# Hybrid block: gated recurrent cells, pooling, memory attention, output projection

A Trainium2 kernel in Tile, and a series of changes to it. Each change is traced through the code, then its result is given.

The kernel handles the sequence in two halves of two 512-token blocks, forming each `Quad` projection from seven products listed in `TOK_ORDER` or `CH_ORDER`. TensorE accumulates into eight PSUM banks (four under `mm`, two each under `aux` and `pt`), with most fp32 operands split into high and low F32R parts that `mm3` multiplies; VectorE and ScalarE evacuate the results, and GpSimd helps to combine operands in SBUF. The split inputs live in 28 single-buffer slots `x0` to `x27`, which the memory key and value preparation also uses at the start. Side work is queued with `later` and released by `tick`, twice per product in `run_tok`. Data dependencies, slot releases and the matmuls marked by `tc.keep_in_program_order` (pinned) set the order.

## The inputs

The reference program's inputs, by name, type and shape:

~~~text
x: float32 [1, 2048, 1024]
mem: float32 [1, 256, 1024]
norm_g: float32 [1, 1024]
w_in: float32 [1, 1024, 4616]
b_gates: float32 [1, 8]
conv_w: float32 [1, 4, 1024]
conv_b: float32 [1, 1024]
mlstm_norm_g: float32 [1, 512]
pool_w: float32 [1, 4, 128, 128]
pool_scale: float32 [1, 512]
mem_norm_g: float32 [1, 1024]
w_mem_kv: float32 [1, 1024, 1024]
w_out: float32 [1, 1536, 1024]
final_norm_g: float32 [1024]
~~~

## The kernel

This version passes the check below. Parts that the changes do not touch are left out, as marked.

~~~python
import math
from contextlib import ExitStack
import numpy as np
import concourse.bacc as bacc
import concourse.bass as bass
import concourse.tile as tile
from concourse import mybir
from concourse.bass_utils import run_bass_kernel_spmd
from concourse.masks import make_identity
F32 = mybir.dt.float32
F32R = mybir.dt.float32r
AF = mybir.ActivationFunctionType
ALU = mybir.AluOpType
AX = mybir.AxisListType
P = 128
SEQ = 2048
D = 1024
KD = D // P
NB = 4
BW = SEQ // NB
NT = SEQ // P
H = 4
GW = 512
NMEM = 256
MT = NMEM // P
KO = 3 * GW // P
WINS = (2, 4, 8, 16)
EPS = 1e-6
BIG = 1e30
SC = 1.0 / math.sqrt(P)
HL = 15
C_NG, C_MG, C_CW, C_CB, C_OG, C_RAT, NCOL = 0, 8, 16, 48, 56, 64, 128
FORMS = ("A11", "S2", "A12", "S1", "S3", "S4", "A22")
CH_ORDER = (("A11", "B11", "P", True), ("S2", "T2", "U", True), ("A12", "B21", "P", False),
            ("S1", "T1", "V", True), ("S3", "T3", "W", True), ("S4", "B22", "V", False), ("A22", "N4", "W", False))
TOK_ORDER = (("A11", "B11", "P", True), ("A12", "B21", "P", False), ("S2", "T2", "U", True),
             ("S1", "T1", "V", True), ("S3", "T3", "W", True), ("S4", "B22", "V", False), ("A22", "N4", "W", False))
def hybrid_block(tc, xT, xn, memT, wch, wuT, wtok, wgt, wkm, wvm, wo, pw, cols, bg, gf, out):
    nc = tc.nc
    V, A, G, T = nc.vector, nc.scalar, nc.gpsimd, nc.tensor
    dma = nc.sync.dma_start
    dma_out = nc.scalar.dma_start
    NC_ = NT * H
    def r32(t):
        return t.bitcast(F32)
    now = [0]
    due = []
    def later(n, fn):
        due.append((now[0] + n, fn))
    def tick():
        now[0] += 1
        ready = [f for t, f in due if t <= now[0]]
        due[:] = [(t, f) for t, f in due if t > now[0]]
        for f in ready:
            f()
    def flush():
        while due:
            tick()
    def pool(name, bufs=1, side="left"):
        cm = tc.tile_pool(name=name, bufs=bufs, side=side, reuse_waits="tile")
        return cm, cm.__enter__()
    def close(cm):
        cm.__exit__(None, None, None)
    with ExitStack() as outer:
        cp = outer.enter_context(tc.tile_pool(name="cp", bufs=1))
        dp = outer.enter_context(tc.tile_pool(name="dp", bufs=1, space=bass.MemoryType.DRAM))
        ps = outer.enter_context(tc.tile_pool(name="ps", bufs=2, space=bass.MemoryType.PSUM))
        def const(shape, name, dtype=F32):
            return cp.tile(shape, dtype, name=name, tag=name)
        def bank(shape, tag):
            return ps.tile(list(shape), F32, name=tag, tag=tag, bufs={"mm": 4}.get(tag, 2))
# ... lines 72 to 88 left out
        d_qk = [dp.tile([P, 4, 8, P], F32, name=f"d_qk{b}", tag=f"d_qk{b}") for b in range(NB)]
        d_y = [dp.tile([P, 4, 8, P], F32, name=f"d_y{b}", tag=f"d_y{b}") for b in range(NB)]
        d_tok = [dp.tile([4, P, 3 * GW], F32, name=f"d_t{b}", tag=f"d_t{b}") for b in range(NB)]
        d_a = dp.tile([NC_, P], F32, name="d_a", tag="d_a")
        d_e = dp.tile([NC_, P], F32, name="d_e", tag="d_e")
        d_km = dp.tile([P, 2, H, NMEM], F32, name="d_km", tag="d_km")
        d_vm = dp.tile([P, 2, MT, GW], F32, name="d_vm", tag="d_vm")
# ... lines 96 to 106 left out
        def misc(shape, name, dtype=F32, tag=None, bufs=None):
            return pools["m"].tile(shape, dtype, name=name, tag=tag or name, bufs=bufs)
        def ev(name, dtype=F32, shape=(P, BW), tag=None):
            tag = tag or (name if name in ("s1", "u2") else "e")
            return ep.tile(list(shape), dtype, name=name, tag=tag, bufs=1 if tag == "e" else 2)
        def small(shape, name):
            return pools["m"].tile(shape, F32, name=name, tag="s" + "_".join(map(str, shape)), bufs=4)
        def xslot(i, shape, name, dtype=F32):
            return xp.tile(shape, dtype, name=name, tag=f"x{i}")
        def mm3(po, ah, al, bh, bl, first, last, pin=False):
            ins = T.matmul(po, ah, bh, start=first, stop=False, skip_group_check=True)
            if pin:
                tc.keep_in_program_order(ins)
            T.matmul(po, ah, bl, start=False, stop=False, skip_group_check=True)
            T.matmul(po, al, bh, start=False, stop=last, skip_group_check=True)
        def rsqrt_mean(dst, src, w, n):
            ms = small([P, 16], "ms")
            V.tensor_scalar(ms[:, :w], src, 1.0 / n, EPS, ALU.mult, ALU.add)
            G.tensor_tensor(dst, ms[:, :w], mhalf[:, :w], ALU.pow)
        def bcast(src_cols, w):
            dg = ev("dg", shape=(P, 4, P), tag="u2")
            for i in range(w):
                V.tensor_scalar(dg[:, i], ident, src_cols[:, i:i + 1], None, ALU.mult)
            pb = bank([P, 4, P], "aux")
            tc.keep_in_program_order(T.matmul(pb[:, :w], ones, dg[:, :w], start=True, stop=True))
            return pb[:, :w].rearrange("p a b -> p (a b)")
        xf = {}
        rbs = {}
        def make_y(s):
            return [[[misc([P, BW], f"y{i}{h}{k}") for k in range(4)] for h in range(2)] for i in range(2)]
        def load_y_raw(s, y, i, h):
            b = 2 * s + i
            for k in range(4):
                dma(y[i][h][k], xT[4 * h + k, :, b * BW:(b + 1) * BW])
        def scale_y(s, y, i, halves=(0, 1)):
            b = 2 * s + i
            if 0 in halves:
                rbs[b] = bcast(rt[:, 4 * b:4 * b + 4], 4)
            rb = rbs[b]
            for h in halves:
                for k in range(4):
                    g = col[:, C_NG + 4 * h + k:C_NG + 4 * h + k + 1]
                    V.scalar_tensor_tensor(y[i][h][k], y[i][h][k], g, rb, ALU.mult, ALU.mult)
        def x_split(f, srcs):
            fi = FORMS.index(f)
            xf[f] = []
            for k in range(4):
                t = xp.tile([P, 2, BW], F32R, name=f"x{f}_{k}", tag=f"x{4 * fi + k}")
                A.activation(t[:, 0], srcs[k], AF.Copy)
                V.tensor_tensor(t[:, 1], srcs[k], r32(t[:, 0]), ALU.subtract)
                xf[f].append(t)
        def x_steps(y):
            (a, b_), (c, d) = y
            e = [misc([P, BW], f"ye{k}") for k in range(4)]
            def each(eng, out, x0, x1, op):
                for k in range(4):
                    eng.tensor_tensor(out[k], x0[k], x1[k], op)
            return {
                "A11": lambda: x_split("A11", a),
                "A12": lambda: x_split("A12", b_),
                "pre": lambda: each(G, e, c, d, ALU.add),
                "S2": lambda: (each(V, c, a, c, ALU.subtract), each(V, a, e, a, ALU.subtract), x_split("S2", a)),
                "S1": lambda: x_split("S1", e),
                "S3": lambda: x_split("S3", c),
                "S4": lambda: (each(G, b_, b_, a, ALU.subtract), x_split("S4", b_)),
                "A22": lambda: x_split("A22", d),
            }
        NWF, NWR = 8, 4
        cache = {}
        class Quad:
            def __init__(self, kind, s, i):
                self.kind, self.s, self.i = kind, s, i
                self.tok = kind == "tok"
                self.order = TOK_ORDER if self.tok else CH_ORDER
                self.cost = 2 if self.tok else 1
                self.forms = {}
                self.held = {}
                self.raw = {}
                self.kept = not (self.tok and i == 0)
            def load(self, cols_=(0, 1)):
                if self.s and self.kept:
                    return
                B = self.raw
                if self.tok:
                    for j in range(2):
                        for h in range(2):
                            if f"B{h + 1}{j + 1}" in B or j not in cols_:
                                continue
                            t = wb.tile([P, 4, 256], F32, name="wr", tag="wr", bufs=4)
# ... lines 196 to 200 left out
                for j, ch in enumerate(js):
                    if ch is None:
                        u = wb.tile([P, D], F32, name="wr", tag="wr", bufs=4)
                        dma(u, wuT[i])
                        pwr = wb.tile([P, P], F32, name="pwr", tag="pwr")
                        dma(pwr, pw[:, i])
                    t = wb.tile([P, KD, P], F32, name="wr", tag="wr", bufs=4)
# ... lines 208 to 217 left out
            def views(self, f, out):
                if self.tok:
                    self.forms[f] = [(out[k // 2][:, 0, k % 2], out[k // 2][:, 1, k % 2]) for k in range(4)]
                else:
                    self.forms[f] = [(out[0][:, 0, k], out[0][:, 1, k]) for k in range(4)]
            def slot(self, f):
                tag = "wf" if room["wf"] else "wr"
                room[tag] -= 1
                self.held.setdefault(f, []).append(tag)
                return wb.tile([P, 2, 2, 256] if self.tok else [P, 2, 4, P], F32R, name="wf", tag=tag, bufs={"wf": NWF, "wr": NWR}[tag])
            def prep(self, f):
                if self.s and self.kept:
                    out = []
                    for kept in cache[self.kind, self.i, f]:
                        t = self.slot(f)
                        dma(r32(t).rearrange("p a b c -> p (a b c)"), kept)
                        out.append(t)
                    self.views(f, out)
                    return
                B = self.raw
                if f == "T2":
                    G.tensor_tensor(B["B11"], B["B12"], B["B11"], ALU.subtract)
                    B["T1"] = B["B11"]
                    t2 = wb.tile([P, 4, 256 if self.tok else P], F32, name="wt2", tag="wt2", bufs=1)
                    V.tensor_tensor(t2, B["B22"], B["T1"], ALU.subtract)
                    B["T2"] = t2
                if f == "T3":
                    V.tensor_tensor(B["B12"], B["B22"], B["B12"], ALU.subtract)
                    B["T3"] = B["B12"]
                if f == "N4":
                    G.tensor_tensor(B["B21"], B["B21"], B["T2"], ALU.subtract)
                    B["N4"] = B["B21"]
                src = B[f]
                out, kept = [], []
                for kk in range(self.cost):
# ... lines 253 to 257 left out
                    if self.kept:
                        n = f"d_{self.kind}{self.i}{f}{kk}"
                        d = dp.tile([P, D], F32, name=n, tag=n)
# ... lines 261 to 274 left out
        def load_upto(q):
            while state["loaded"] <= quads.index(q):
                quads[state["loaded"]].load()
                state["loaded"] += 1
# ... lines 279 to 293 left out
        def used(q, f):
            for tag in q.held.pop(f):
                room[tag] += 1
            pump()
# ... lines 298 to 331 left out
        def run_tok(q, step=None, pinned=False):
            n_, s = q.i, q.s
            func = (AF.Copy, AF.Sigmoid, AF.Silu)[n_]
            banks = {}
            s1, u2 = [None, None], [None, None]
            def store(t, i, j, bk):
                dma_out(d_tok[2 * s + i][2 * bk:2 * bk + 2, :, n_ * GW + 256 * j:n_ * GW + 256 * j + 256].rearrange("t p w -> p t w"),
                        t.rearrange("p (t w) -> p t w", t=2))
            for n, (xfm, wfm, acc, opens) in enumerate(q.order):
                if step is not None:
                    step(n)
                if opens:
                    tag = "mm" if acc in ("P", "V") else "pt"
                    banks[acc] = [bank([P, 2, 256], tag) for _ in range(2)]
                for bk in range(2):
                    pp = banks[acc][bk]
                    for r in range(2):
                        sl = slice((2 * bk + r) * P, (2 * bk + r + 1) * P)
                        for k in range(4):
                            wh, wl = q.forms[wfm][k]
                            xt = xf[xfm][k]
                            mm3(pp[:, r], xt[:, 0, sl], xt[:, 1, sl], wh, wl, opens and k == 0 and r == 0, k == 3,
                                pin=k == 0 and (opens and r == 1 or pinned and r == 0))
                    pf = pp.rearrange("p a b -> p (a b)")
                    if n == 0:
                        s1[bk] = ev("s1")
                        A.activation(s1[bk], pf, AF.Copy)
                    elif n == 1:
                        c11 = ev("c11", tag="u2")
                        A.activation(c11, pf, func)
                        store(c11, 0, 0, bk)
                    elif n == 2:
                        u2[bk] = ev("u2")
                        V.tensor_tensor(u2[bk], pf, s1[bk], ALU.add)
                    elif n == 3:
                        V.tensor_tensor(s1[bk], pf, u2[bk], ALU.add)
                    elif n == 4:
                        t = s1[bk]
                        V.tensor_tensor(t, pf, t, ALU.add)
                        if n_:
                            A.activation(t, t, func)
                        store(t, 1, 1, bk)
                    elif n == 5:
                        t = ev("c12", tag="s1")
                        V.tensor_tensor(t, pf, u2[bk], ALU.add)
                        if n_:
                            A.activation(t, t, func)
                        store(t, 0, 1, bk)
                    else:
                        t = u2[bk]
                        V.tensor_tensor(t, pf, t, ALU.add)
                        if n_:
                            A.activation(t, t, func)
                        store(t, 1, 0, bk)
                    if bk == 1:
                        used(q, wfm)
                    tick()
        def gates(s):
            g1, g2 = bank([P, BW], "aux"), bank([P, BW], "aux")
            gs = [ev(f"gs{i}", tag="u2") for i in range(2)]
            def prod(pp, f, wt, k0, first, last):
                for k in range(4):
                    w = wt[:, (k0 + k) * 16:(k0 + k) * 16 + P]
                    T.matmul(pp, w, xf[f][k][:, 0], start=first and k == 0, stop=False, skip_group_check=True)
                    T.matmul(pp, w, xf[f][k][:, 1], start=False, stop=last and k == 3, skip_group_check=True)
            prod(g1, "A11", wgp, 0, True, True)
            ga = ev("ga")
            V.tensor_copy(ga[0:16], g1[0:16])
            prod(g2, "S3", wgn, 0, True, False)
            prod(g1, "A12", wgp, 4, False, True)
            V.tensor_copy(gs[0][0:16], g1[0:16])
            prod(g2, "A22", wgp, 4, False, True)
            V.tensor_tensor(gs[1][0:16], g2[0:16], ga[0:16], ALU.add)
            def finish_gates():
                for i in range(2):
                    b = 2 * s + i
                    pg = bank([P, 4, 8], "aux")
                    for t in range(4):
                        T.matmul(pg[:, t], gs[i][0:16, t * P:(t + 1) * P], e16[0:16], start=True, stop=True)
                    V.tensor_tensor(gat[:, 4 * b:4 * b + 4], pg, bgb.unsqueeze(1).to_broadcast([P, 4, 8]), ALU.add)
            return finish_gates
        mhl = []
        def mem_load():
            pr = bank([P, MT], "pt")
            for i in range(4):
                raw = xslot(8 + i, [P, 2, NMEM], "mraw")
                dma(raw, memT[2 * i:2 * i + 2].rearrange("k p m -> p k m"))
                t = xslot(24 + i, [P, 2, 2, NMEM], f"mhl{i}", F32R)
                mhl.append(t)
                for q in range(2):
                    k = 2 * i + q
                    g = col[:, C_MG + k:C_MG + k + 1]
                    A.activation(t[:, 0, q], raw[:, q], AF.Copy, scale=g)
                    V.scalar_tensor_tensor(t[:, 1, q], raw[:, q], g, r32(t[:, 0, q]), ALU.mult, ALU.subtract)
                    sq = xslot(6 + q, [P, NMEM], "msq")
                    A.activation(sq, raw[:, q], AF.Square)
                    for m in range(MT):
                        ins = T.matmul(pr[:, m:m + 1], sq[:, m * P:(m + 1) * P], ones[:, 0:1],
                                       start=k == 0 and m == 0, stop=k == KD - 1, skip_group_check=True)
                        tc.keep_in_program_order(ins)
            rsqrt_mean(rm, pr, MT, D)
        def square_rows(src, dst, slot):
            xr = xslot(slot, [P, D], "rows")
            dma(xr, src)
            A.activation(xr, xr, AF.Square, accum_out=dst)
        def block_rows(b):
            for t in range(4 * b, 4 * b + 4):
                square_rows(xn[t * P:(t + 1) * P], ssq[:, t:t + 1], (4, 5, 16, 17)[t % 4])
        nmw = [0]
        def mem_w(src, shape):
            n = nmw[0] % 2
            nmw[0] += 1
            raw = xslot(18 + n, shape, "mwraw")
            dma(raw, src)
            hi = xslot(20 + 2 * n, shape, "mwh", F32R)
            lo = xslot(21 + 2 * n, shape, "mwl", F32R)
            A.activation(hi, raw, AF.Copy)
            V.tensor_tensor(lo, raw, r32(hi), ALU.subtract)
            return hi, lo
        pkm = []
        def mem_k(h, W):
            pp = bank([P, NMEM], "mm")
            for k in range(KD):
                t = mhl[k // 2]
                mm3(pp, W[0][:, k], W[1][:, k], t[:, 0, k % 2], t[:, 1, k % 2], k == 0, k == KD - 1, pin=k == 0)
            pkm.append(pp)
        def mem_k_out(h):
            pp = pkm[h]
            raw = xslot(12 + h % 2, [P, NMEM], "kmt")
            V.tensor_tensor(raw, pp, rmb, ALU.mult)
            hl = xslot(14 + h % 2, [P, 2, NMEM], "kmhl", F32R)
            A.activation(hl[:, 0], raw, AF.Copy)
            V.tensor_tensor(hl[:, 1], raw, r32(hl[:, 0]), ALU.subtract)
            dma_out(d_km[:, :, h], r32(hl))
        pvm = []
        def mem_v(q, W):
            if q == 0:
                pvm.extend(bank([P, GW], "aux") for _ in range(MT))
            for i in range(MT):
                for kk in range(2):
                    k = 2 * q + kk
                    sl = slice(i * P, (i + 1) * P)
                    mm3(pvm[i], mhl[q][:, 0, kk, sl], mhl[q][:, 1, kk, sl], W[0][:, kk], W[1][:, kk], k == 0, k == KD - 1, pin=kk == 0)
            if q == 3:
                for i in range(MT):
                    raw = xslot(20 + i, [P, GW], "vmt")
                    V.tensor_scalar(raw, pvm[i], rm[:, i:i + 1], None, ALU.mult)
                    hl = xslot(24 + i, [P, 2, GW], "vmhl", F32R)
                    A.activation(hl[:, 0], raw, AF.Copy)
                    V.tensor_tensor(hl[:, 1], raw, r32(hl[:, 0]), ALU.subtract)
                    dma_out(d_vm[:, :, i], r32(hl))
        mcm, pools["m"] = pool("m0")
        dma(col, cols)
        y = make_y(0)
        xs = x_steps(y)
        mem_load()
        W = [mem_w(wkm[0], [P, KD, P])]
        block_rows(0)
        rsqrt_mean(rt[:, 0:4], ssq[:, 0:4], 4, D)
        W.append(mem_w(wkm[1], [P, KD, P]))
        load_y_raw(0, y, 0, 0)
        quads[0].load((0,))
        mem_k(0, W[0])
        W.append(mem_w(wkm[2], [P, KD, P]))
        scale_y(0, y, 0, (0,))
        xs["A11"]()
# ... lines 498 to 517 left out
        def first(n):
            if n == 1:
# ... lines 520 to 523 left out
                mem_k_out(2)
                W.append(mem_w(wkm[3], [P, KD, P]))
                load_y_raw(0, y, 1, 1)
                load_upto(quads[0])
            elif n == 2:
                scale_y(0, y, 1)
                xs["pre"]()
                Wv.append(mem_w(wvm[0], [P, 2, GW]))
            elif 3 <= n < 7:
                if n == 3:
                    mem_k(3, W[3])
                    mem_k_out(3)
                    Wv.append(mem_w(wvm[1], [P, 2, GW]))
                mem_v(n - 3, Wv[n - 3])
                if n < 5:
                    Wv.append(mem_w(wvm[n - 1], [P, 2, GW]))
            for m, f in ((3, "S2"), (5, "S1"), (6, "S3"), (7, "S4"), (10, "A22")):
                if n == m:
                    xs[f]()
        for n in range(12):
            later(n + 1, lambda n=n: first(n))
        it = iter(quads)
        run_tok(next(it), pinned=True)
        flush()
        close(mcm)
        def conv_tiles():
            return ([misc([P, 3 + 2 * BW], "text", bufs=2) for _ in range(2)],
                    [misc([P, 2 * BW], "cacc", bufs=2) for _ in range(2)])
        def conv(q, tiles=None):
# ... lines 553 to 556 left out
            def finish_ch(j):
                t, jj = ts[j], 2 * q.i + j
                if s == 0:
                    V.tensor_copy(halo[:, jj, 0:3], t[:, 2 * BW:2 * BW + 3])
                w = lambda i: col[:, C_CW + 4 * jj + i:C_CW + 4 * jj + i + 1]
                c = cs[j]
                A.activation(c, t[:, 3:], AF.Identity, scale=w(3), bias=col[:, C_CB + jj:C_CB + jj + 1])
                def tap(i):
                    V.scalar_tensor_tensor(c, t[:, i:i + 2 * BW], w(i), c, ALU.mult, ALU.add)
                def end():
                    A.activation(c, c, AF.Silu)
                    for i in range(2):
                        dma_out(d_qk[2 * s + i][:, :, jj, :], c[:, i * BW:(i + 1) * BW].rearrange("p (a b) -> p a b", a=4))
                for i in range(3):
                    later(i + 1, lambda i=i: tap(2 - i))
                later(5, end)
            def done(n, pp):
                if n == 1:
                    later(1, lambda: finish_ch(1))
                if n == 2:
                    later(1, lambda: finish_ch(0))
            run_ch(q, ts[0][:, 3:3 + BW], ts[1][:, 3:3 + BW], ts[0][:, 3 + BW:], ts[1][:, 3 + BW:], done)
        def row_norms(t):
            xr = misc([P, D], "xnr")
            dma(xr, xn[t * P:(t + 1) * P])
            A.activation(xr, xr, AF.Square, accum_out=ssq[:, t:t + 1])
        def gate_stats():
# ... lines 584 to 592 left out
            V.tensor_scalar(w2, w1, -1.0, None, ALU.add)
            V.tensor_tensor(w2, e1, w2, ALU.subtract)
            V.reciprocal(w1, w1)
            V.tensor_tensor(w2, w2, w1, ALU.mult)
            V.tensor_tensor(l1, l1, w2, ALU.add)
            V.tensor_scalar(u2, fg, 0.0, None, ALU.min)
            V.tensor_tensor(fl2(lf), fl2(u2), l1, ALU.subtract)
            V.tensor_copy(igc, ig)
            gts = [misc([NC_, 8, P], f"gts{i}", tag="usum", bufs=2) for i in range(2)]
            igT, lfT, bT, aT, cm, Am, Em, wT, fl = (gts[i // 8][:, i % 8] for i in range(9))
            rows = misc([1, 6, NC_], "rows")
            bL, gm, mn, mp_, dc = (rows[:, i] for i in range(5))
            mpc, nal = small([P, 1], "mpc"), small([P, 1], "nal")
            def s1():
                for dst, t in ((igT, igc), (lfT, lf)):
                    pt = bank([NC_, P], "aux")
                    T.transpose(pt, fl2(t), ident)
                    V.tensor_copy(dst, pt)
                V.tensor_tensor_scan(bT, ones[:NC_], lfT, 0.0, ALU.mult, ALU.add)
                V.tensor_tensor(aT, igT, bT, ALU.subtract)
                V.tensor_tensor_scan(cm, ones[:NC_], aT, -3e38, ALU.mult, ALU.max)
# ... lines 614 to 642 left out
            def s4():
                pt = bank([P, 3, NC_], "aux")
                for i, t in enumerate((aT, wT, fl)):
                    T.transpose(pt[:, i], t, ident[:NC_, :NC_])
                V.tensor_copy(tcols, pt)
            for i, f in enumerate((s1, s2, s3, s4)):
                later(3 * i + 3, f)
        def emit_y(slot, b, pp, z):
            V.tensor_tensor(z, pp, z, ALU.mult)
            dma(d_y[b][:, :, slot, :], z.rearrange("p (a b) -> p a b", a=4))
        def attend(h, b, src, z):
            qh = misc([P, BW], "qh", F32R, bufs=2)
            ql = misc([P, BW], "ql", F32R, bufs=2)
            A.activation(qh, src, AF.Copy)
            V.tensor_tensor(ql, src, r32(qh), ALU.subtract)
            pes, pts, tt = [], [], []
            def scores(half):
                pS = bank([P, 2, NMEM], "aux")
                for i in range(2):
                    sl = slice((2 * half + i) * P, (2 * half + i + 1) * P)
                    mm3(pS[:, i], qh[:, sl], ql[:, sl], kv["k"][h][:, 0], kv["k"][h][:, 1], True, True)
                nm = small([P, 2], "nmx")
                V.tensor_reduce(nm, pS, AX.X, ALU.max)
                V.tensor_scalar(nm, nm, -SC, None, ALU.mult)
                pe = misc([P, 2, NMEM], "pe", bufs=2)
                sm = small([P, 2], "smx")
                for i in range(2):
                    A.activation(pe[:, i], pS[:, i], AF.Exp, scale=SC, bias=nm[:, i:i + 1], accum_out=sm[:, i:i + 1])
                V.reciprocal(sm, sm)
                for i in range(2):
                    V.tensor_scalar(pe[:, i], pe[:, i], sm[:, i:i + 1], None, ALU.mult)
                pes.append(pe)
            def transposes(half):
                if half == 0:
                    pts.extend(bank([P, BW], "pt") for _ in range(MT))
                for m in range(MT):
                    for i in range(2):
                        o = (2 * half + i) * P
                        T.transpose(pts[m][:, o:o + P], pes[half][:, i, m * P:(m + 1) * P], ident)
                if half == 1:
                    for m in range(MT):
                        th = misc([P, BW], "th", F32R, bufs=2)
                        tl = misc([P, BW], "tl", F32R, bufs=2)
                        A.activation(th, pts[m], AF.Copy)
                        V.tensor_tensor(tl, pts[m], r32(th), ALU.subtract)
                        tt.append((th, tl))
            def pv():
                po = bank([P, BW], "aux")
                sl = slice(h * P, (h + 1) * P)
                for m in range(MT):
                    mm3(po, kv["vmh"][:, m, sl], kv["vml"][:, m, sl], tt[m][0], tt[m][1], m == 0, m == MT - 1)
                emit_y(4 + h, b, po, z)
            later(2, lambda: scores(0))
            later(3, lambda: scores(1))
            later(5, lambda: transposes(0))
            later(6, lambda: transposes(1))
            later(8, pv)
        def attention(q):
            s, h = q.s, q.i
            zs = [misc([P, BW], "z", bufs=3) for _ in range(2)]
            q1 = ev("q1")
            def done(n, pp):
                if n == 0:
                    attend(h, 2 * s, pp, zs[0])
                elif n == 1:
                    A.activation(zs[0], zs[0], AF.Silu)
                elif n == 3:
                    A.activation(zs[1], zs[1], AF.Silu)
                else:
                    attend(h, 2 * s + 1, q1, zs[1])
            run_ch(q, None, zs[0], q1, zs[1], done)
        def pooling(q):
            s, g = q.s, q.i
            win = WINS[g]
            L = 2 * BW
# ... lines 718 to 723 left out
            def sums():
# ... lines 725 to 727 left out
                def add(step):
                    src = cur[0]
                    t = misc([P, HL + L], "usum", bufs=2)
                    o = HL - (win - 2 * step)
                    V.tensor_tensor(t[:, o:], src[:, o:], src[:, o - step:HL + L - step], ALU.add)
                    cur[0] = t
                def diff():
                    src = cur[0]
                    if s == 0:
                        V.tensor_tensor(src[:, HL:HL + 16], src[:, HL:HL + 16], col[:, C_RAT + 16 * g:C_RAT + 16 * g + 16], ALU.mult)
                    p = src[:, HL:]
                    V.scalar_tensor_tensor(p, p, 1.0 / win, u[:, HL:], ALU.mult, ALU.subtract)
                def end():
                    V.tensor_tensor(z, cur[0][:, HL:], z, ALU.mult)
                    for i in range(2):
                        dma_out(d_y[2 * s + i][:, :, g, :], z[:, i * BW:(i + 1) * BW].rearrange("p (a b) -> p a b", a=4))
                n = win.bit_length() - 1
                for i in range(n):
                    (add if i == 0 else lambda st: later(i, lambda: add(st)))(1 << i)
                later(n, diff)
                later(n + 1, end)
            def half(i):
                t = halves[0]
                a = HL + i * BW
                V.tensor_tensor(t[:, a:a + BW], u[:, a:a + BW], u[:, a - 1:a - 1 + BW], ALU.add)
                if s == 0 and i == 0:
                    V.tensor_tensor(t[:, HL:HL + 16], t[:, HL:HL + 16], col[:, C_RAT + 16 * g:C_RAT + 16 * g + 16], ALU.mult)
                V.scalar_tensor_tensor(t[:, a:a + BW], t[:, a:a + BW], 1.0 / win, u[:, a:a + BW], ALU.mult, ALU.subtract)
                def out():
                    zi = z[:, i * BW:(i + 1) * BW]
                    V.tensor_tensor(zi, t[:, a:a + BW], zi, ALU.mult)
                    dma_out(d_y[2 * s + i][:, :, g, :], zi.rearrange("p (a b) -> p a b", a=4))
                later(4, out) if i == 0 else out()
            halves = [misc([P, HL + L], "usum", bufs=2)] if g == 0 else None
            def done(n, pp):
                if g == 0 and n == 0:
                    later(1, lambda: half(0))
                if g == 0 and n == 2:
                    if s == 0:
                        G.tensor_copy(uhalo[:, g, 0:HL], u[:, L:L + HL])
                    half(1)
                    return
                if n == 1:
                    A.activation(z[:, 0:BW], z[:, 0:BW], AF.Silu)
                elif n == 3:
                    A.activation(z[:, BW:], z[:, BW:], AF.Silu)
                elif n == 2:
                    later(1, sums)
            run_ch(q, u[:, HL:HL + BW], z[:, 0:BW], u[:, HL + BW:], z[:, BW:], done)
        def row_norms(t):
            xr = misc([P, D], "xnr")
            dma(xr, xn[t * P:(t + 1) * P])
            A.activation(xr, xr, AF.Square, accum_out=ssq[:, t:t + 1])
        def mixed_stage(s):
            kcm[0], kp = pool(f"kp{s}")
            kv["k0"] = kp.tile([P, 2, NMEM], F32R, name="k0", tag="k0")
            dma_out(r32(kv["k0"]), d_km[:, :, 0])
            mcm, pools["m"] = pool(f"m1{s}")
            tiles = conv_tiles()
            later(1, gates(s))
            if s:
                tick()
                gate_stats()
            for i in range(4):
                conv(next(it), tiles if i == 0 else None)
                if not s:
                    row_norms(8 + 2 * i)
                    row_norms(9 + 2 * i)
                pooling(next(it))
            if not s:
                rsqrt_mean(rt[:, 8:16], ssq[:, 8:16], 8, D)
            flush()
            close(mcm)
        def attention_stage(s, step=None):
            mcm, pools["m"] = pool(f"m2{s}")
            kmhl = misc([P, 2, H - 1, NMEM], "kmhl", F32R)
            vmhl = misc([P, 2, MT, GW], "vmhl", F32R)
            dma_out(r32(kmhl), d_km[:, :, 1:])
            dma_out(r32(vmhl), d_vm)
            kv["k"] = [kv["k0"]] + [kmhl[:, :, h] for h in range(H - 1)]
            kv["vmh"], kv["vml"] = vmhl[:, 0], vmhl[:, 1]
            for _ in range(4):
                attention(next(it))
            run_tok(next(it), step, pinned=True)
            flush()
            close(mcm)
            close(kcm[0])
        kv = {}
        kcm = [None]
        mixed_stage(0)
        attention_stage(0)
        mcm, pools["m"] = pool("m4")
        y = make_y(1)
        for i in range(2):
# ... lines 822 to 849 left out
        def prep_wo(i):
            k = korder[i]
            wl = xp.tile([P, D], F32R, name=f"wol{k}", tag=f"x{wslots[i] + 1}")
            woh[k] = xp.tile([P, D], F32R, name=f"woh{k}", tag=f"x{wslots[i]}")
            if i < 8:
                raw = xp.tile([P, D], F32, name="woraw", tag=f"x{2 - 2 * (i % 2)}")
            else:
                raw = wb.tile([P, D], F32, name="woraw", tag="wr", bufs=4)
            wol[k] = wl
            dma(raw, wo[k])
            if k >= 8:
                A.activation(woh[k], raw, AF.Copy)
                V.tensor_tensor(wl, raw, r32(woh[k]), ALU.subtract)
            else:
                g = col[:, C_OG + k:C_OG + k + 1]
                A.activation(woh[k], raw, AF.Copy, scale=g)
                V.scalar_tensor_tensor(wl, raw, g, r32(woh[k]), ALU.mult, ALU.subtract)
        yraw = {}
        def load_y(c):
            b, cc = divmod(c, 4)
            yraw[c] = (fp if c % 2 else xp).tile([P, 8, P], F32, name="yr", tag="yr" if c % 2 else "x0")
            dma(yraw[c], d_y[b][:, cc])
        def split_y(c):
            yr = yraw.pop(c)
            yh = xp.tile([P, 8, P], F32R, name="ybh", tag=f"x{1 + c % 2}")
            yl = (fp if c % 2 else xp).tile([P, 8, P], F32R, name="ybl", tag="ybl" if c % 2 else "x3")
            A.activation(yh, yr, AF.Copy)
            G.tensor_tensor(yl, yr, r32(yh), ALU.subtract)
            ybs[c] = yh, yl
        def last_step(n):
            if n == 2:
                load_y(0)
                split_y(0)
            elif n > 2:
                prep_wo(2 * n - 6)
                prep_wo(2 * n - 5)
        ybs = {}
        mixed_stage(1)
        attention_stage(1, last_step)
# ... lines 889 to 894 left out
        def out_k(c, i, ys, cols_=(0, 1)):
            k = korder[i]
            yh, yl = (t[:, k - 4] if k >= 4 else t[:, k] for t in ys)
            ops = ((yh, woh[k]), (yh, wol[k]), (yl, woh[k]))
            seq = [(p_, n) for p_ in range(3) for n in cols_]
            if i == 0:
                seq.sort(key=lambda t: t[1])
            for p_, n in seq:
                l, w = ops[p_]
                T.matmul(outs[c][n], l, w[:, n * 512:(n + 1) * 512], start=i == 0 and p_ == 0, stop=i == KO - 1 and p_ == 2)
        load_y(1)
        load_y(2)
        split_y(1)
        gfb = fp.tile([P, D], F32, name="gfb", tag="gfb")
        dma(gfb, gf.partition_broadcast(P))
        scm, sp = pool("sp", 2)
        aS, wS, fS = (tcols[:, i] for i in range(3))
        def st(shape, name, dtype=F32):
            return sp.tile(shape, dtype, name=name, tag=name)
        loaded, yas = {}, {}
        def load_chunk(c, dma=nc.sync.dma_start):
            b, cc = divmod(c, 4)
            hs = slice(c * H, (c + 1) * H)
            qk = st([P, 8, P], "qk")
            dma(qk, d_qk[b][:, cc])
            Ab = st([P, H, P], "Ab")
            dma(Ab, d_a[hs].partition_broadcast(P))
            Eb = st([P, H, P], "Eb")
            if c > 0:
                dma(Eb, d_e[hs].partition_broadcast(P))
            if c < NV:
                vts.append(sp.tile([P, H, P + 1], F32, name=f"vt{c}", tag=f"vt{c}", bufs=1))
                G.memset(vts[c][:, :, P:P + 1], 1.0)
            vt = vts[c % NV]
            dma(vt[:, :, 0:P], d_tok[b][cc, :, 0:GW].rearrange("p (h d) -> p h d", h=H))
            gz = st([P, 2, H, P], "gz")
            dma(gz.rearrange("p a h d -> p (a h d)"), d_tok[b][cc, :, GW:3 * GW])
            loaded[c] = qk, Ab, Eb, vt, gz
        def cell(c):
# ... lines 934 to 946 left out
            kw = sp.tile([P, H, P], F32, name="kw", tag="kw")
            hh = st([P, H, P], "hh")
            pN = []
            def s_scores():
                pS = bank([P, H, P], "aux")
                for h in range(H):
                    T.matmul(pS[:, h], qk[:, H + h], qk[:, h], start=True, stop=True)
                V.tensor_tensor(Dm, pS, Dm, ALU.mult)
            def s_kt():
                pK = bank([P, H, P], "aux")
                for h in range(H):
                    T.transpose(pK[:, h], qk[:, H + h], ident)
                V.tensor_tensor(kw, pK, wS[:, hs].unsqueeze(2).to_broadcast([P, H, P]), ALU.mult)
            def s_num(half):
                pN.append(bank([P, 2, 256], "pt"))
                for i in range(2):
                    h = 2 * half + i
                    if c > 0:
                        T.matmul(pN[half][:, i, 0:P + 1], Eb[:, h], Co[:, h], start=True, stop=False)
                    T.matmul(pN[half][:, i, 0:P + 1], Dm[:, h], vt[:, h], start=c == 0, stop=True)
            def s_kv(half):
                pC = bank([P, 2, 256], "aux")
                for i in range(2):
# ... lines 970 to 995 left out
            def s_y():
                pY = bank([P, H, P], "aux")
                for h in range(H):
                    T.transpose(pY[:, h], hh[:, h], ident)
                yh = st([P, H, P], "yah", F32R)
                yl = st([P, H, P], "yal", F32R)
                A.activation(yh, pY, AF.Copy)
                V.tensor_tensor(yl, pY, r32(yh), ALU.subtract)
                yas[c] = yh, yl
# ... lines 1005 to 1007 left out
            def nums():
                s_num(0)
                s_num(1)
                s_h()
# ... lines 1012 to 1038 left out
        NV = 3
# ... lines 1040 to 1042 left out
        Cn = [sp.tile([P, H, P + 1], F32, name=f"Cn{i}", tag=f"Cn{i}", bufs=1) for i in range(2)]
# ... lines 1044 to 1048 left out
        for c in range(NT):
            xr = st([P, D], "xr")
            dma(xr, xn[c * P:(c + 1) * P])
            if c + 1 < NT:
                outs[c + 1] = [bank([P, 512], "mm") for n in range(2)]
                for i in range(8):
                    if i == 0:
                        cell(c + 1)
                    out_k(c + 1, i, ybs[c + 1])
                    tick()
                    if i == 1 and c + 2 < NT:
                        split_y(c + 2)
                        if c + 3 < NT:
                            load_y(c + 3)
                    if i == 5 and c + 2 < NT:
                        load_chunk(c + 2)
                while c not in yas or (c == NT - 2 and due):
                    tick()
                for i in range(8, KO):
# ... lines 1068 to 1083 left out
    def chtile(w, c0):
        return w[:, c0:c0 + P].reshape(KD, P, P).transpose(1, 0, 2).reshape(P, D)
    chs = [j * P for j in range(8)] + [o + j * P for o in (3080, 3592, 4104) for j in range(4)]
    wch = np.stack([chtile(win, c) for c in chs]).reshape(20, P, KD, P)
    def moving(w, nk):
        kk = w.shape[0] // P // nk
        return w.reshape(kk, nk, P, w.shape[1]).transpose(0, 2, 1, 3).reshape(kk, P, nk * w.shape[1])
# ... lines 1091 to 1108 left out
def kernel(**inputs):
    arrays = {f"in_{n}_dram": a for n, a in _layout(inputs).items()}
    nc = bacc.Bacc("TRN2", target_bir_lowering=False, num_devices=1, dynamic_dma_scratch_size=1024)
    args = [nc.dram_tensor(n, a.shape, mybir.dt.from_np(a.dtype), kind="ExternalInput").ap() for n, a in arrays.items()]
    out = nc.dram_tensor("out_0_dram", (SEQ, D), F32, kind="ExternalOutput").ap()
    with tile.TileContext(nc, schedule_with_timeline_sim=True) as tc:
        hybrid_block(tc, *args, out)
    r = run_bass_kernel_spmd(nc, [arrays], core_ids=[0])
    return r.results[0]["out_0_dram"].reshape(1, SEQ, D)
~~~

## The check

Each version is built for the chip and then run in the instruction-level simulator with its race detector on. The run must end, and the outputs must be finite and agree with the reference within bounds. A version can fail by a data race (a PSUM bank conflict among them), a semaphore race, a deadlock, NaN or inf, wrong values, a read of memory that it has not written, or a refusal by the build. The simulator fills memory that was never written with NaN and refuses most reads of bytes that still belong to an earlier tile. Tile gives a tile its slot at its first write; tiles of one tag take their slots in the order in which the code first writes them, while other ready work may be reordered; a deadlock over slots is found when the kernel is built.

## Change 1, to the kernel above

This one passes the check and is taken as given; some later changes start from it.

~~~diff
--- before.py
+++ after.py
@@ -598,8 +598,8 @@
             V.tensor_scalar(u2, fg, 0.0, None, ALU.min)
             V.tensor_tensor(fl2(lf), fl2(u2), l1, ALU.subtract)
             V.tensor_copy(igc, ig)
-            gts = [misc([NC_, 8, P], f"gts{i}", tag="usum", bufs=2) for i in range(2)]
-            igT, lfT, bT, aT, cm, Am, Em, wT, fl = (gts[i // 8][:, i % 8] for i in range(9))
+            gts = [misc([NC_, 4, P], f"gts{i}") for i in range(3)]
+            igT, lfT, bT, aT, cm, Am, Em, wT, fl = (gts[i // 4][:, i % 4] for i in range(9))
             rows = misc([1, 6, NC_], "rows")
             bL, gm, mn, mp_, dc = (rows[:, i] for i in range(5))
             mpc, nal = small([P, 1], "mpc"), small([P, 1], "nal")
@@ -660,7 +660,7 @@
                 pS = bank([P, 2, NMEM], "aux")
                 for i in range(2):
                     sl = slice((2 * half + i) * P, (2 * half + i + 1) * P)
-                    mm3(pS[:, i], qh[:, sl], ql[:, sl], kv["k"][h][:, 0], kv["k"][h][:, 1], True, True)
+                    mm3(pS[:, i], qh[:, sl], ql[:, sl], kv["kmh"][:, h], kv["kml"][:, h], True, True)
                 nm = small([P, 2], "nmx")
                 V.tensor_reduce(nm, pS, AX.X, ALU.max)
                 V.tensor_scalar(nm, nm, -SC, None, ALU.mult)
@@ -746,27 +746,7 @@
                     (add if i == 0 else lambda st: later(i, lambda: add(st)))(1 << i)
                 later(n, diff)
                 later(n + 1, end)
-            def half(i):
-                t = halves[0]
-                a = HL + i * BW
-                V.tensor_tensor(t[:, a:a + BW], u[:, a:a + BW], u[:, a - 1:a - 1 + BW], ALU.add)
-                if s == 0 and i == 0:
-                    V.tensor_tensor(t[:, HL:HL + 16], t[:, HL:HL + 16], col[:, C_RAT + 16 * g:C_RAT + 16 * g + 16], ALU.mult)
-                V.scalar_tensor_tensor(t[:, a:a + BW], t[:, a:a + BW], 1.0 / win, u[:, a:a + BW], ALU.mult, ALU.subtract)
-                def out():
-                    zi = z[:, i * BW:(i + 1) * BW]
-                    V.tensor_tensor(zi, t[:, a:a + BW], zi, ALU.mult)
-                    dma_out(d_y[2 * s + i][:, :, g, :], zi.rearrange("p (a b) -> p a b", a=4))
-                later(4, out) if i == 0 else out()
-            halves = [misc([P, HL + L], "usum", bufs=2)] if g == 0 else None
             def done(n, pp):
-                if g == 0 and n == 0:
-                    later(1, lambda: half(0))
-                if g == 0 and n == 2:
-                    if s == 0:
-                        G.tensor_copy(uhalo[:, g, 0:HL], u[:, L:L + HL])
-                    half(1)
-                    return
                 if n == 1:
                     A.activation(z[:, 0:BW], z[:, 0:BW], AF.Silu)
                 elif n == 3:
@@ -779,9 +759,6 @@
             dma(xr, xn[t * P:(t + 1) * P])
             A.activation(xr, xr, AF.Square, accum_out=ssq[:, t:t + 1])
         def mixed_stage(s):
-            kcm[0], kp = pool(f"kp{s}")
-            kv["k0"] = kp.tile([P, 2, NMEM], F32R, name="k0", tag="k0")
-            dma_out(r32(kv["k0"]), d_km[:, :, 0])
             mcm, pools["m"] = pool(f"m1{s}")
             tiles = conv_tiles()
             later(1, gates(s))
@@ -800,20 +777,17 @@
             close(mcm)
         def attention_stage(s, step=None):
             mcm, pools["m"] = pool(f"m2{s}")
-            kmhl = misc([P, 2, H - 1, NMEM], "kmhl", F32R)
+            kmhl = misc([P, 2, H, NMEM], "kmhl", F32R)
             vmhl = misc([P, 2, MT, GW], "vmhl", F32R)
-            dma_out(r32(kmhl), d_km[:, :, 1:])
+            dma_out(r32(kmhl), d_km)
             dma_out(r32(vmhl), d_vm)
-            kv["k"] = [kv["k0"]] + [kmhl[:, :, h] for h in range(H - 1)]
-            kv["vmh"], kv["vml"] = vmhl[:, 0], vmhl[:, 1]
+            kv["kmh"], kv["kml"], kv["vmh"], kv["vml"] = kmhl[:, 0], kmhl[:, 1], vmhl[:, 0], vmhl[:, 1]
             for _ in range(4):
                 attention(next(it))
             run_tok(next(it), step, pinned=True)
             flush()
             close(mcm)
-            close(kcm[0])
         kv = {}
-        kcm = [None]
         mixed_stage(0)
         attention_stage(0)
         mcm, pools["m"] = pool("m4")
~~~

## Change 2, on top of change 1

~~~diff
--- before.py
+++ after.py
@@ -124,7 +124,7 @@
             V.tensor_scalar(ms[:, :w], src, 1.0 / n, EPS, ALU.mult, ALU.add)
             G.tensor_tensor(dst, ms[:, :w], mhalf[:, :w], ALU.pow)
         def bcast(src_cols, w):
-            dg = ev("dg", shape=(P, 4, P), tag="u2")
+            dg = ev("dg", shape=(P, 4, P))
             for i in range(w):
                 V.tensor_scalar(dg[:, i], ident, src_cols[:, i:i + 1], None, ALU.mult)
             pb = bank([P, 4, P], "aux")
@@ -357,7 +357,7 @@
                         s1[bk] = ev("s1")
                         A.activation(s1[bk], pf, AF.Copy)
                     elif n == 1:
-                        c11 = ev("c11", tag="u2")
+                        c11 = ev("c11")
                         A.activation(c11, pf, func)
                         store(c11, 0, 0, bk)
                     elif n == 2:
@@ -372,7 +372,7 @@
                             A.activation(t, t, func)
                         store(t, 1, 1, bk)
                     elif n == 5:
-                        t = ev("c12", tag="s1")
+                        t = ev("c12")
                         V.tensor_tensor(t, pf, u2[bk], ALU.add)
                         if n_:
                             A.activation(t, t, func)
@@ -529,15 +529,16 @@
                 scale_y(0, y, 1)
                 xs["pre"]()
                 Wv.append(mem_w(wvm[0], [P, 2, GW]))
-            elif 3 <= n < 7:
-                if n == 3:
-                    mem_k(3, W[3])
-                    mem_k_out(3)
-                    Wv.append(mem_w(wvm[1], [P, 2, GW]))
-                mem_v(n - 3, Wv[n - 3])
-                if n < 5:
-                    Wv.append(mem_w(wvm[n - 1], [P, 2, GW]))
-            for m, f in ((3, "S2"), (5, "S1"), (6, "S3"), (7, "S4"), (10, "A22")):
+            elif n == 3:
+                mem_k(3, W[3])
+                mem_k_out(3)
+                Wv.append(mem_w(wvm[1], [P, 2, GW]))
+                xs["S2"]()
+            elif 4 <= n < 8:
+                mem_v(n - 4, Wv[n - 4])
+                if n < 6:
+                    Wv.append(mem_w(wvm[n - 2], [P, 2, GW]))
+            for m, f in ((5, "S1"), (6, "S3"), (8, "S4"), (10, "A22")):
                 if n == m:
                     xs[f]()
         for n in range(12):
@@ -740,7 +741,7 @@
                 def end():
                     V.tensor_tensor(z, cur[0][:, HL:], z, ALU.mult)
                     for i in range(2):
-                        dma_out(d_y[2 * s + i][:, :, g, :], z[:, i * BW:(i + 1) * BW].rearrange("p (a b) -> p a b", a=4))
+                        dma(d_y[2 * s + i][:, :, g, :], z[:, i * BW:(i + 1) * BW].rearrange("p (a b) -> p a b", a=4))
                 n = win.bit_length() - 1
                 for i in range(n):
                     (add if i == 0 else lambda st: later(i, lambda: add(st)))(1 << i)
@@ -838,22 +839,18 @@
                 g = col[:, C_OG + k:C_OG + k + 1]
                 A.activation(woh[k], raw, AF.Copy, scale=g)
                 V.scalar_tensor_tensor(wl, raw, g, r32(woh[k]), ALU.mult, ALU.subtract)
-        yraw = {}
         def load_y(c):
             b, cc = divmod(c, 4)
-            yraw[c] = (fp if c % 2 else xp).tile([P, 8, P], F32, name="yr", tag="yr" if c % 2 else "x0")
-            dma(yraw[c], d_y[b][:, cc])
-        def split_y(c):
-            yr = yraw.pop(c)
+            yr = xp.tile([P, 8, P], F32, name="yr", tag="x0")
+            dma(yr, d_y[b][:, cc])
             yh = xp.tile([P, 8, P], F32R, name="ybh", tag=f"x{1 + c % 2}")
             yl = (fp if c % 2 else xp).tile([P, 8, P], F32R, name="ybl", tag="ybl" if c % 2 else "x3")
             A.activation(yh, yr, AF.Copy)
             G.tensor_tensor(yl, yr, r32(yh), ALU.subtract)
-            ybs[c] = yh, yl
+            return yh, yl
         def last_step(n):
             if n == 2:
-                load_y(0)
-                split_y(0)
+                ybs[0] = load_y(0)
             elif n > 2:
                 prep_wo(2 * n - 6)
                 prep_wo(2 * n - 5)
@@ -876,9 +873,7 @@
             for p_, n in seq:
                 l, w = ops[p_]
                 T.matmul(outs[c][n], l, w[:, n * 512:(n + 1) * 512], start=i == 0 and p_ == 0, stop=i == KO - 1 and p_ == 2)
-        load_y(1)
-        load_y(2)
-        split_y(1)
+        ybs[1] = load_y(1)
         gfb = fp.tile([P, D], F32, name="gfb", tag="gfb")
         dma(gfb, gf.partition_broadcast(P))
         scm, sp = pool("sp", 2)
@@ -1031,9 +1026,7 @@
                     out_k(c + 1, i, ybs[c + 1])
                     tick()
                     if i == 1 and c + 2 < NT:
-                        split_y(c + 2)
-                        if c + 3 < NT:
-                            load_y(c + 3)
+                        ybs[c + 2] = load_y(c + 2)
                     if i == 5 and c + 2 < NT:
                         load_chunk(c + 2)
                 while c not in yas or (c == NT - 2 and due):
~~~

The change moves `dg`, `c11` and `c12` to tag `e`, runs `mem_v` one step later, stores pooled output through `dma`, and merges `split_y` into `load_y`. Two things are to be checked: whether the single `e` slot passes between `dg`, `c11`, `c12`, `ga` and `q1` without a circular wait, and whether `mem_v` finishes with its `x` slots before `S3`, `S4` and `A22` take them.

`ev` puts `dg`, `c11`, `c12`, `ga` and `q1` under tag `e` with one buffer. Their last readers are the `ones` matmul for `dg`, the `store` DMAs for `c11` and `c12`, the `gs[1]` sum for `ga`, and the `qh` and `ql` writes for `q1`. In the first `run_tok`, `c11` of bank 0 is followed at tick 3 by `first(2)`, which writes `dg`, and then by `c11` of bank 1. The pinned `ones` matmul between them needs `dg` and an `aux` bank. None of these readers needs a later `e` tile, so the slot passes on in code order.

`first(4)` to `first(7)` run `mem_v(0)` to `mem_v(3)`. `x18` and `x19` hold raw `wvm[2]` and `wvm[3]`, split in `first(4)` and `first(5)`; `S3` follows in `first(6)`. `x20` and `x21` are read by `mem_v(2)`, then hold `vmt`; `x22` and `x23` are read by `mem_v(3)`; `S4` takes all four in `first(8)`. `mem_v(3)` is the last reader of `mhl`, and `vmhl` is stored, before `A22` in `first(10)`. Each tenant's last reader precedes its successor.

Verdict: it passes the check.

Result: the version passed the check.

## Change 3, to the kernel above

~~~diff
--- before.py
+++ after.py
@@ -360,12 +360,13 @@
                         c11 = ev("c11", tag="u2")
                         A.activation(c11, pf, func)
                         store(c11, 0, 0, bk)
-                    elif n == 2:
-                        u2[bk] = ev("u2")
-                        V.tensor_tensor(u2[bk], pf, s1[bk], ALU.add)
-                    elif n == 3:
-                        V.tensor_tensor(s1[bk], pf, u2[bk], ALU.add)
-                    elif n == 4:
+                    elif xfm in ("S2", "S1"):
+                        if xfm == "S2":
+                            u2[bk] = ev("u2")
+                            V.tensor_tensor(u2[bk], pf, s1[bk], ALU.add)
+                        if n == 3:
+                            V.tensor_tensor(s1[bk], banks["V"][bk].rearrange("p a b -> p (a b)"), u2[bk], ALU.add)
+                    elif xfm == "S3":
                         t = s1[bk]
                         V.tensor_tensor(t, pf, t, ALU.add)
                         if n_:
@@ -678,7 +679,9 @@
                 for m in range(MT):
                     for i in range(2):
                         o = (2 * half + i) * P
-                        T.transpose(pts[m][:, o:o + P], pes[half][:, i, m * P:(m + 1) * P], ident)
+                        ins = T.transpose(pts[m][:, o:o + P], pes[half][:, i, m * P:(m + 1) * P], ident)
+                        if h == H - 1 and m == i == 0:
+                            tc.keep_in_program_order(ins)
                 if half == 1:
                     for m in range(MT):
                         th = misc([P, BW], "th", F32R, bufs=2)
@@ -690,7 +693,8 @@
                 po = bank([P, BW], "aux")
                 sl = slice(h * P, (h + 1) * P)
                 for m in range(MT):
-                    mm3(po, kv["vmh"][:, m, sl], kv["vml"][:, m, sl], tt[m][0], tt[m][1], m == 0, m == MT - 1)
+                    mm3(po, kv["vmh"][:, m, sl], kv["vml"][:, m, sl], tt[m][0], tt[m][1], m == 0, m == MT - 1,
+                        pin=h == H - 1)
                 emit_y(4 + h, b, po, z)
             later(2, lambda: scores(0))
             later(3, lambda: scores(1))
~~~

The change selects part of the evacuation in `run_tok` by `xfm` rather than by `n`, and keeps the last head's first transposes and `pv` matmuls in program order. Two things are to be checked: whether each branch combines the same bank with `s1` and `u2` in the required order, and whether the pinned order lets `pts` and the `U` and `W` banks obtain their `pt` slots without a circular wait.

`TOK_ORDER` gives `S2` at `n` 2, `S1` at 3 and `S3` at 4. So `u2` is `U` plus `s1`, then `s1` is `banks["V"][bk]` (the same bank as `pf`) plus `u2`, then `W` is added to `s1`. Banks and order are right.

The last head's second `attend` puts `transposes(0)` five ticks on and `transposes(1)` six. The output of `done(2)` is formed by the last product, and `run_ch` ticks at most once per product, since pooling's `out`, five ticks after `done(0)`, already reads the `Silu` of `done(1)`, three products on. `run_tok` ticks after each bank, so one `U` bank of `n == 2` falls between the two calls. `transposes(0)` gives both `pt` slots to `pts[0]` and `pts[1]`. The `U` bank's opening matmul is pinned and waits for one of them.

`pts[0]` is released by its `th` and `tl` copies, which need `transposes(1)`. The diff pins that call's first transpose, which stands after the `U` matmul in program order and so waits for it. `pts[1]` is no way out: its `th` is that call's second tile of tag `th` and is first written after the one for `pts[0]`. `U` waits for `pts`, `pts` for the pinned transpose, and that transpose for `U`.

Verdict: it deadlocks.

Result: the version deadlocked.

~~~text
DeadlockException: Deadlock detected!
Tile pt_3757 (needed by I-3759, InstMatmult from kernel.py::117) is waiting for a slot of tag 'pt' (without tag= or offset=, a tile's tag is its name) of pool 'ps' (bufs=2); all of that tag's slots are held by pt_3751, pt_3752.
Tile wf_3824 (needed by I-3825, InstActivation from kernel.py::255) is waiting for a slot of tag 'wf' (without tag= or offset=, a tile's tag is its name) of pool 'wb' (bufs=8); all of that tag's slots are held by wf_3472, wf_3477, wf_3542, wf_3547, wf_3651, wf_3656, wf_3741, wf_3746.
Tile wr_3840 (needed by I-3841, InstDMACopy from kernel.py::196) is waiting for a slot of tag 'wr' (without tag= or offset=, a tile's tag is its name) of pool 'wb' (bufs=4); all of that tag's slots are held by wr_3163, wr_3834, wr_3836, wr_3838.
[cut]
~~~

## Change 4, on top of change 2

~~~diff
--- before.py
+++ after.py
@@ -471,10 +471,10 @@
                 for kk in range(2):
                     k = 2 * q + kk
                     sl = slice(i * P, (i + 1) * P)
-                    mm3(pvm[i], mhl[q][:, 0, kk, sl], mhl[q][:, 1, kk, sl], W[0][:, kk], W[1][:, kk], k == 0, k == KD - 1, pin=kk == 0)
+                    mm3(pvm[i], mhl[q][:, 0, kk, sl], mhl[q][:, 1, kk, sl], W[0][:, kk], W[1][:, kk], k == 0, k == KD - 1)
             if q == 3:
                 for i in range(MT):
-                    raw = xslot(20 + i, [P, GW], "vmt")
+                    raw = xslot(18 + i, [P, GW], "vmt")
                     V.tensor_scalar(raw, pvm[i], rm[:, i:i + 1], None, ALU.mult)
                     hl = xslot(24 + i, [P, 2, GW], "vmhl", F32R)
                     A.activation(hl[:, 0], raw, AF.Copy)
@@ -484,8 +484,9 @@
         dma(col, cols)
         y = make_y(0)
         xs = x_steps(y)
+        W = []
         mem_load()
-        W = [mem_w(wkm[0], [P, KD, P])]
+        W.append(mem_w(wkm[0], [P, KD, P]))
         block_rows(0)
         rsqrt_mean(rt[:, 0:4], ssq[:, 0:4], 4, D)
         W.append(mem_w(wkm[1], [P, KD, P]))
~~~

The change removes the program-order pin from `mem_v`, places `vmt` in slots `x18` and `x19` instead of `x20` and `x21`, and creates `W` before `mem_load`. Two things are to be checked: whether the earlier tenants of `x18` and `x19` can be released before `vmt` is written, and whether the unpinned matmuls accumulate into `pvm` in an order that keeps each opening matmul first.

`first(6)` runs `xs["S3"]`, and `x_split` puts its third and fourth tiles in `x18` and `x19`. `mem_v(3)` runs in `first(7)`, so `vmt`, now also in `x18` and `x19`, is first written after `S3` and must wait for the `S3` tiles to be released. Their readers include `prod(g2, "S3", wgn, 0, True, False)` in `gates(0)`, whose loop over `k` reads all four tiles.

`g1` and `g2` are `aux` banks, and `aux` has two slots. `pvm[0]` and `pvm[1]` hold both from `mem_v(0)` on, and only the `V.tensor_scalar` that writes `vmt` reads them out. Thus `vmt` waits for `x18` and `x19`, those wait for the matmuls into `g2`, `g2` waits for an `aux` slot, and both slots wait for `vmt`. No member can start, and the build deadlocks.

The matmuls of `mem_v` into one `pvm[i]` all write the same 512 columns, so write-after-write dependencies keep the opening `k == 0` matmul first without the pin. The early `W = []` changes no instruction.

Verdict: it deadlocks.

Result: the version deadlocked.

~~~text
DeadlockException: Deadlock detected!
Tile pwr_1432 (needed by I-1433, InstDMACopy from kernel.py::206) is waiting for a slot of tag 'pwr' (without tag= or offset=, a tile's tag is its name) of pool 'wb' (bufs=1); all of that tag's slots are held by pwr_1042.
Tile aux_1045 (needed by I-1046, InstMatmult from kernel.py::213) is waiting for a slot of tag 'aux' (without tag= or offset=, a tile's tag is its name) of pool 'ps' (bufs=2); all of that tag's slots are held by aux_688, aux_689.
Tile vmt_876 (needed by I-877, InstTensorScalarPtr from kernel.py::478) is waiting for a slot of tag 'x18' of pool 'xp' (bufs=1); all of that tag's slots are held by xS3_2_820.
Tile vmt_882 (needed by I-883, InstTensorScalarPtr from kernel.py::478) is waiting for a slot of tag 'x19' of pool 'xp' (bufs=1); all of that tag's slots are held by xS3_3_823.
[cut]
~~~

## Change 5, to the kernel above

~~~diff
--- before.py
+++ after.py
@@ -453,7 +453,7 @@
             pp = bank([P, NMEM], "mm")
             for k in range(KD):
                 t = mhl[k // 2]
-                mm3(pp, W[0][:, k], W[1][:, k], t[:, 0, k % 2], t[:, 1, k % 2], k == 0, k == KD - 1, pin=k == 0)
+                mm3(pp, W[0][:, k], W[1][:, k], t[:, 0, k % 2], t[:, 1, k % 2], k == 0, k == KD - 1)
             pkm.append(pp)
         def mem_k_out(h):
             pp = pkm[h]
@@ -466,15 +466,15 @@
         pvm = []
         def mem_v(q, W):
             if q == 0:
-                pvm.extend(bank([P, GW], "aux") for _ in range(MT))
+                pvm.extend(bank([P, GW], "pt") for _ in range(MT))
             for i in range(MT):
                 for kk in range(2):
                     k = 2 * q + kk
                     sl = slice(i * P, (i + 1) * P)
-                    mm3(pvm[i], mhl[q][:, 0, kk, sl], mhl[q][:, 1, kk, sl], W[0][:, kk], W[1][:, kk], k == 0, k == KD - 1, pin=kk == 0)
+                    mm3(pvm[i], mhl[q][:, 0, kk, sl], mhl[q][:, 1, kk, sl], W[0][:, kk], W[1][:, kk], k == 0, k == KD - 1)
             if q == 3:
                 for i in range(MT):
-                    raw = xslot(20 + i, [P, GW], "vmt")
+                    raw = xslot(18 + i, [P, GW], "vmt")
                     V.tensor_scalar(raw, pvm[i], rm[:, i:i + 1], None, ALU.mult)
                     hl = xslot(24 + i, [P, 2, GW], "vmhl", F32R)
                     A.activation(hl[:, 0], raw, AF.Copy)
@@ -484,8 +484,9 @@
         dma(col, cols)
         y = make_y(0)
         xs = x_steps(y)
+        W = []
         mem_load()
-        W = [mem_w(wkm[0], [P, KD, P])]
+        W.append(mem_w(wkm[0], [P, KD, P]))
         block_rows(0)
         rsqrt_mean(rt[:, 0:4], ssq[:, 0:4], 4, D)
         W.append(mem_w(wkm[1], [P, KD, P]))
~~~

The change unpins the matmuls of `mem_k` and `mem_v`, moves `pvm` from `aux` to `pt` banks, places `vmt` in `x18` and `x19`, and creates `W` before `mem_load`. Two things are to be checked: whether `pvm` can release its `pt` slots without waiting on pinned `run_tok` matmuls that need them, and whether `vmt` comes before the `S3` split in `x18` and `x19`.

`mem_v(0)` runs in `first(3)` at tick 4, the end of `n == 1`, so `pvm[0]` and `pvm[1]` take both `pt` slots before `U` opens at `n == 2`. The pinned opening matmul of `U` waits until the `vmt` scaling has read `pvm`, after `mem_v(3)` in `first(6)`. `mem_v(1)` to `mem_v(3)` are written behind that matmul, but none of their matmuls is pinned, so they run ahead when ready. They read `mhl` and the splits from `mem_w`, whose slots pass on through `mem_k(3)` in an `mm` bank and the earlier `mem_v` calls. None of these reads `U`, so `pvm` is released and `U` follows. Matmuls into one `pvm[i]` write the same columns, and their dependencies keep `k == 0` first.

Inside `first(6)`, `mem_v(n - 3, Wv[n - 3])` precedes the loop that runs `xs["S3"]`. `x18` therefore passes from raw `wvm[2]` to `vmt` to `S3`, and `x19` from raw `wvm[3]` to `vmt` to `S3`. `vmt` is read by its `vmhl` split, which does not read `S3`; both slots come free for it.

Verdict: it passes the check.

Result: the version passed the check.

## Change 6, on top of change 1

~~~diff
--- before.py
+++ after.py
@@ -559,7 +559,7 @@
                 if s == 0:
                     V.tensor_copy(halo[:, jj, 0:3], t[:, 2 * BW:2 * BW + 3])
                 w = lambda i: col[:, C_CW + 4 * jj + i:C_CW + 4 * jj + i + 1]
-                c = cs[j]
+                c = misc([P, 2 * BW], "cacc", bufs=2)
                 A.activation(c, t[:, 3:], AF.Identity, scale=w(3), bias=col[:, C_CB + jj:C_CB + jj + 1])
                 def tap(i):
                     V.scalar_tensor_tensor(c, t[:, i:i + 2 * BW], w(i), c, ALU.mult, ALU.add)
@@ -650,7 +650,7 @@
         def emit_y(slot, b, pp, z):
             V.tensor_tensor(z, pp, z, ALU.mult)
             dma(d_y[b][:, :, slot, :], z.rearrange("p (a b) -> p a b", a=4))
-        def attend(h, b, src, z):
+        def attend(h, b, src, z, gap=1):
             qh = misc([P, BW], "qh", F32R, bufs=2)
             ql = misc([P, BW], "ql", F32R, bufs=2)
             A.activation(qh, src, AF.Copy)
@@ -692,11 +692,11 @@
                 for m in range(MT):
                     mm3(po, kv["vmh"][:, m, sl], kv["vml"][:, m, sl], tt[m][0], tt[m][1], m == 0, m == MT - 1)
                 emit_y(4 + h, b, po, z)
-            later(2, lambda: scores(0))
-            later(3, lambda: scores(1))
-            later(5, lambda: transposes(0))
-            later(6, lambda: transposes(1))
-            later(8, pv)
+            later(gap, lambda: scores(0))
+            later(2 * gap, lambda: scores(1))
+            later(3 * gap, lambda: transposes(0))
+            later(4 * gap, lambda: transposes(1))
+            later(6 * gap, pv)
         def attention(q):
             s, h = q.s, q.i
             zs = [misc([P, BW], "z", bufs=3) for _ in range(2)]
~~~

The change takes a new `cacc` tile inside `finish_ch` instead of using `cs[j]`, and schedules the parts of `attend` at earlier ticks set by `gap`. Two things are to be checked: whether the `cacc` tiles get and release their two slots in the order `finish_ch` first writes them, and whether the earlier `pts` writes share the `pt` slots with the `U` and `W` banks without a circular wait.

Each call of `finish_ch` takes its own `c` under tag `cacc`, first written by the `AF.Identity` activation. Three taps follow, and `end`, five ticks on, applies `Silu` and issues two `d_qk` stores; `tap` and `end` close over that call's `c`. The tag keeps two buffers of 4096 bytes per partition. `cs[j]` is no longer written there, and a slot is given at the first write. A third `c` waits for the first one's stores, which need `t`, `col` and nothing from a later `cacc`. The slots pass on in write order.

`transposes(0)` gives `pt` slots to `pts[0]` and `pts[1]`; `transposes(1)`, one tick later, completes them, and the `th` and `tl` copies release them. None of these instructions is pinned. In `CH_ORDER` only `S2` feeds `U`, while `S3` opens `W` and `A22` closes it; those matmuls read input and weight forms, no `pts`. A `pts` tile waiting for `W` therefore closes no circle. Before `run_tok` opens `U` it ticks four times, and the last head's transposes are due three and four ticks after `attend`. The earlier `pv` still finds its `z` through `Silu`: in the kernel above, pooling's `out` reads `z[:, 0:BW]` five ticks after `done(0)`, and `half(1)` reads `z[:, BW:]` inside `done(2)`.

Verdict: it passes the check.

Result: the version passed the check.
